# A change to a kernel

A Trainium2 kernel in Tile. Each change is traced through the code before it is run; then its result is given, and at the end why.

## The inputs

From the reference program:

~~~python
D_MODEL = 1024
BATCH = 1
SEQ = 1024
DEPTH = 1
HD = 64
QBLK = 128
A_GROUPS = 3
A_HEADS = 8
A_PATTERNS = ((128, 1), (512, 4), (2048, 16))
A_QKV_W = A_GROUPS * A_HEADS * HD
BRANCH_W = A_HEADS * HD
B_HEADS = 8
B_KV = 2
NSA_CMP_BLK = 32
NSA_CMP_STRIDE = 16
NSA_CMP_HIDDEN = 256
NSA_SEL_BLK = 64
NSA_N_SEL = 16
NSA_WINDOW = 512
C_HEADS = 8
C_KV = 2
C_WINDOW = 128
N_BRANCH = 3
DEEPNORM_ALPHA = (2 * DEPTH) ** 0.25
DEEPNORM_BETA = (8 * DEPTH) ** -0.25
LN_EPS = 1e-5
NEG = -1e30
FORCE_SCORE = 1e4
ATTN_SCALE = HD ** -0.5
IN_WIDTHS = (A_QKV_W, A_QKV_W, A_QKV_W, BRANCH_W,
             B_HEADS * HD, B_KV * HD, B_KV * HD, B_KV * HD, B_KV * HD, B_KV * HD, B_KV * HD,
             BRANCH_W, B_HEADS * 3,
             C_HEADS * HD, C_KV * HD, C_KV * HD, BRANCH_W,
             N_BRANCH * D_MODEL)
IN_COLS = sum(IN_WIDTHS)
kernel_name = "hybrid_dilated_nsa_swa_gated_deepnorm"
_drawn_inputs = setup_inputs
def setup_inputs(seed: int = 0) -> dict:
    key = jax.random.key(seed)
    ks = jax.random.split(key, 11)
    x = jax.random.normal(ks[0], (BATCH, SEQ, D_MODEL), jnp.float32)
    w_in = jax.random.normal(ks[1], (DEPTH, D_MODEL, IN_COLS), jnp.float32) * D_MODEL ** -0.5
    b_in = 0.02 * jax.random.normal(ks[2], (DEPTH, IN_COLS), jnp.float32)
    w_cmp1 = jax.random.normal(ks[3], (DEPTH, 2, NSA_CMP_BLK * HD, NSA_CMP_HIDDEN), jnp.float32) * (NSA_CMP_BLK * HD) ** -0.5
    w_cmp2 = jax.random.normal(ks[4], (DEPTH, 2, NSA_CMP_HIDDEN, HD), jnp.float32) * NSA_CMP_HIDDEN ** -0.5
    cmp_pos = 0.02 * jax.random.normal(ks[5], (DEPTH, 2, NSA_CMP_BLK, HD), jnp.float32)
    sinks = 0.5 * jax.random.normal(ks[6], (DEPTH, C_HEADS), jnp.float32)
    w_branch = jax.random.normal(ks[7], (DEPTH, N_BRANCH, BRANCH_W, D_MODEL), jnp.float32) * (BRANCH_W ** -0.5 * DEEPNORM_BETA)
    w_out = jax.random.normal(ks[8], (DEPTH, D_MODEL, D_MODEL), jnp.float32) * (D_MODEL ** -0.5 * DEEPNORM_BETA)
    ln_g = 1.0 + 0.02 * jax.random.normal(ks[9], (DEPTH, D_MODEL), jnp.float32)
    ln_b = 0.02 * jax.random.normal(ks[10], (DEPTH, D_MODEL), jnp.float32)
    return {"x": x, "w_in": w_in, "b_in": b_in, "w_cmp1": w_cmp1, "w_cmp2": w_cmp2,
            "cmp_pos": cmp_pos, "sinks": sinks, "w_branch": w_branch, "w_out": w_out,
            "ln_g": ln_g, "ln_b": ln_b}
def setup_inputs(seed=0):
    import zlib
    import numpy as np
    out = dict(_drawn_inputs(seed))
    spreads = {}
    factors = {'b_in': 8.0, 'cmp_pos': 64.0, 'sinks': 23.617, 'ln_g': 8.107, 'ln_b': 8.315}
    for name, (base, spread) in spreads.items():
        noise = np.random.default_rng([zlib.crc32(name.encode()), seed]).standard_normal(out[name].shape)
        drawn = base * np.exp(spread * noise) if base else spread * noise
        out[name] = __import__('jax').numpy.asarray(drawn.astype(out[name].dtype))
    for name, factor in factors.items():
        out[name] = (out[name] * factor).astype(out[name].dtype)
    return out
~~~

## The kernel

This version passes the check below. Parts that the changes do not touch are left out, as marked.

~~~python
from contextlib import ExitStack
import numpy as np
import concourse.bass as bass
import concourse.tile as tile
from concourse import mybir
from concourse._compat import with_exitstack
F32 = mybir.dt.float32
F32R = mybir.dt.float32r
AF = mybir.ActivationFunctionType
OP = mybir.AluOpType
PSUM = bass.MemoryType.PSUM
P = 128
S = 1024
D = 1024
KT = 8
NB = 8
BIG = 1.0e30
INIT = 3.0e38
ALPHA = 2.0 ** 0.25
EPS = 1e-5
SEL_W, CMP_W = 1024, 120
TILES = {}
# ... lines 23 to 31 left out
    TILES[_x] = _n
# ... lines 33 to 35 left out
        TILES[_x, _p] = _n
# ... lines 37 to 41 left out
NT = _n
# ... lines 43 to 46 left out
    at = dict(zip(names, np.concatenate([[0], np.cumsum(w)[:-1]])))
    cols = np.zeros((NT, P), np.int64)
    i = np.arange(P)
    for key, n in TILES.items():
        if isinstance(key, str):
            cols[n] = at[key] + i
        elif key[0] in ("aq", "ak", "av"):
# ... lines 54 to 82 left out
    rows = (p >= 31).astype(f)
    return np.concatenate([ident, rows, sel, far, cmp_, g1, g2, g0, c], axis=1)
C_ID, C_ROW, C_SEL = 0, 128, 129
C_A = C_SEL + SEL_W + P + CMP_W
C_C = C_A + 768
B_STRIP = SEL_W + P + CMP_W
NG, NH, NE, NPS = 23, 36, 4, 4
LAG_MID, LAG_BACK = 3.5, 2.0
NWOP = 9
C1, C2 = 2, 4
AHEAD, AHEAD_LAST, Y_FIRST = 2, 2, "b"
A_BR = dict(by_tile=1, wide=True)
C_BR = dict(by_tile=1)
NPR = 3
C_FIRST, B_FIRST = (2, 0), (5, 3)
A_FILL = {(0, 0): 1, (0, 2): 2, (0, 3): 3, (0, 4): 3, (0, 5): 1, (0, 6): 1, (0, 7): 1, (3, 5): 1, (3, 7): 1}
T_FILL = ((0, 1), (1, 1), (1, 1), (1, 2))
ORDER = {"c": ((0, 1, 2, 3), (4, 5, 6, 7)), "b": ((0, 1, 2, 3), (6, 7, 4, 5))}
@with_exitstack
def trunk(ctx: ExitStack, tc: tile.TileContext, xt, x, w, wg, bt, bv, bg, w1, w2, pos, sinks, wbr, wout,
          lng, lnb, const, out):
    nc = tc.nc
    a_slope = [float(2.0 ** (-8.0 * (i + 1) / 24)) for i in range(24)]
    b_slope = [float(2.0 ** -(i + 1)) for i in range(8)]
    cpool = ctx.enter_context(tc.tile_pool(name="cpool", bufs=1))
    dpsum = tc.tile_pool(name="psum", bufs=8, space=PSUM)
    psum = dpsum.__enter__()
    dram = ctx.enter_context(tc.tile_pool(name="dram", bufs=1, space=bass.MemoryType.DRAM))
    ident = cpool.tile([P, P], F32, name="ident")
    btile = cpool.tile([P, NT], F32, name="btile")
    sink = cpool.tile([P, 8], F32, name="sink")
    nsink = cpool.tile([P, 8], F32, name="nsink")
    gts = cpool.tile([P, 8, 24], F32, name="gts")
    rowm = cpool.tile([P, 1], F32, name="rowm")
    ydram, ystored = {}, {}
    hdram = {}
    def load(dst, src):
        nc.sync.dma_start(out=dst, in_=src)
    def store(dst, src):
        nc.sync.dma_start(out=dst, in_=src)
    free = {"act": 0.0, "dve": 0.0, "pool": 0.0, "now": 0.0}
    def busy(e, us):
        free[e] = max(free[e], free["now"]) + us
    def pick(**us):
        e = min(us, key=lambda k: max(free[k], free["now"]) + us[k])
        busy(e, us[e])
        return e
    def width(ap):
        return int(np.prod(ap.shape[1:])) / 1000.0
    def evac_copy(o, i):
        n = width(i)
        if pick(act=0.05 + 0.84 * n, dve=0.07 + 1.04 * n) == "act":
            nc.scalar.copy(o, i)
        else:
            nc.vector.tensor_copy(o, i)
    def high(o, i):
        n = width(i)
        if pick(act=0.1 + 0.84 * n, dve=0.07 + 0.53 * n) == "act":
            nc.scalar.copy(o, i)
        else:
            nc.vector.tensor_copy(o, i)
    def combine(op, o, a, b):
        n = width(a)
        e = nc.gpsimd if pick(dve=0.07 + 1.04 * n, pool=0.1 + 2.2 * n) == "pool" else nc.vector
        e.tensor_tensor(o, a, b, op=op)
    def split(o_hi, o_lo, i):
        high(o_hi, i)
        combine(OP.subtract, o_lo, i, o_hi.bitcast(F32))
    def mm3(ps, hi, lo, mh, ml, first, last):
        n = len(mh)
        for k in range(n):
            h, l = hi[:, k * P:(k + 1) * P], lo[:, k * P:(k + 1) * P]
            nc.tensor.matmul(ps, h, mh[k], start=(first and k == 0), stop=False, skip_group_check=True)
            nc.tensor.matmul(ps, h, ml[k], start=False, stop=False, skip_group_check=True)
            nc.tensor.matmul(ps, l, mh[k], start=False, stop=(last and k == n - 1), skip_group_check=True)
    XOPS = ("b11", "t4", "b22", "t3", "b21", "t2", "t1")
    dpool = tc.tile_pool(name="dpool", bufs=2)
    dp = dpool.__enter__()
    xh, xl = {}, {}
    for o in XOPS:
        xh[o] = [dp.tile([P, 512], F32R, name=f"xh_{o}{j}", bufs=1) for j in range(4)]
        xl[o] = [dp.tile([P, 512], F32R, name=f"xl_{o}{j}", bufs=1) for j in range(4)]
    pairs = [(("mg", 0, 0), ("mg", 0, 1)), (("mg", 0, 2), ("mg", 0, 3)), (("cq", 0), ("cq", 1)), (("cq", 2), ("cq", 3)), ("ck", "cv")]
    for p in (0, 2):
        for g in range(3):
            pairs += [((t, p, g), (t, p + 1, g)) for t in ("aq", "ak")]
# ... lines 169 to 172 left out
    for b in range(3):
        pairs += [(("mg", b, d), ("mg", b, d + 1)) for d in range(0, 8, 2) if b or d > 2]
    order = pairs[::-1]
    def weights(n1, n2):
        return dp.tile([P, 2, 1024], F32, tag="raw", name=f"w{n1}", bufs=2), n1, n2
    def wsplit(v, o, n, hi, lo, e):
        both = dp.tile([P, 2, 512], F32R, tag="wop", name=f"{o}_{n}", bufs=NWOP)
        hi[o], lo[o] = both[:, 0], both[:, 1]
        nc.scalar.copy(hi[o], v)
        e.tensor_sub(lo[o], v, hi[o].bitcast(F32))
    def w_sums(v, raw, e):
        v["a11"], v["a12"], v["a22"] = raw[:, 0, :512], raw[:, 0, 512:], raw[:, 1, 512:]
        e.tensor_add(v["s1"], raw[:, 1, :512], v["a22"])
        e.tensor_sub(v["s2"], v["s1"], v["a11"])
        e.tensor_sub(v["s4"], v["a12"], v["s2"])
        e.tensor_sub(v["s3"], v["a11"], raw[:, 1, :512])
    def xsplit(o, j, v):
        nc.scalar.copy(xh[o][j], v)
        nc.vector.tensor_sub(xl[o][j], v, xh[o][j].bitcast(F32))
    def two(tag, name, bufs):
        t_ = dp.tile([P, 2, 512], F32, tag=tag, name=name, bufs=bufs)
        return t_[:, 0], t_[:, 1]
    wgt = dp.tile([P, 4 * KT, 32], F32, tag="tm", name="wgt", bufs=3)[:, :KT]
    load(wgt, wg)
    gp = psum.tile([P, NB, 24], F32, tag="ps", name="gp")
    early = []
    def start_pair(k1, k2):
        raw, n1, n2 = weights(TILES[k1], TILES[k2])
        load(raw[:, 0], w[n1])
        u = {"raw": raw, "hi": {}, "lo": {}, "done": 0}
        u["ps"] = [psum.tile([P, 512], F32, tag="ps", name=f"de{n1}_{i}") for i in range(2)]
        for i, o in enumerate(("a11", "a12")):
            wsplit(raw[:, 0, i * 512:(i + 1) * 512], o, n1, u["hi"], u["lo"], nc.vector)
        early.append(u)
    ts = []
    def tsplits():
        j, v = ts.pop(0)
        for o in ("t2", "t1", "t3", "t4"):
            xsplit(o, j, v[o])
    for j in range(4):
        r = []
        for i in range(2):
            if 2 * j + i < 5:
                t_ = dp.tile([P, S], F32, tag="out", name=f"xr{i}{j}", bufs=5)
                load(t_, xt[j + 4 * i])
                r.append((t_[:, :512], t_[:, 512:]))
            else:
                t_ = dp.tile([P, 2, 512], F32, tag="wop", name=f"xr{i}{j}", bufs=NWOP)
# ... lines 221 to 234 left out
        nc.vector.tensor_sub(v["t1"], r[0][1], v["b11"])
        nc.vector.tensor_sub(v["t2"], v["b22"], v["t1"])
        nc.vector.tensor_sub(v["t3"], v["b22"], r[0][1])
        nc.vector.tensor_sub(v["t4"], v["b21"], v["t2"])
# ... lines 239 to 249 left out
        if j == 3:
            load(btile, bt)
            for i, (u, (k1, k2)) in enumerate(zip(early, order)):
# ... lines 253 to 256 left out
                u["ps"].append(psum.tile([P, 512], F32, tag="ps", name=f"de{TILES[k1]}_2"))
# ... lines 258 to 260 left out
    def small_setup():
        load(ident, const[:, C_ID:C_ID + P])
        load(rowm, const[:, C_ROW:C_ROW + 1])
        load(sink, sinks.to_broadcast([P, 8]))
        nc.vector.tensor_scalar(nsink, sink, -1.0, None, op0=OP.mult)
    def gates_b():
        bgb = dp.tile([P, 24], F32, tag="sel2", name="bgb", bufs=1)
        load(bgb, bg.to_broadcast([P, 24]))
        nc.vector.tensor_tensor(gts, gp, bgb[:, None, :].to_broadcast([P, 8, 24]), op=OP.add)
        nc.scalar.activation(gts, gts, AF.Tanh, scale=0.5)
        nc.vector.tensor_scalar(gts, gts, 0.5, 0.5, op0=OP.mult, op1=OP.add)
        nc.vector.tensor_scalar(gts[:, 0, 0:24:3], gts[:, 0, 0:24:3], rowm, None, op0=OP.mult)
    def stack(key, o):
        hi = [dp.tile([P, S], F32R, tag="out", name="hi", bufs=5) for s in range(2)]
        half_ = [(slice(0, 64), slice(64, 128)), (slice(64, 128), slice(0, 64))]
        if key[0] == "aq":
            def view(t):
                return t.rearrange("p (b i r) -> p b r i", b=8, r=4)
            for t, (a, b) in zip(hi, half_):
                to = t.rearrange("p (b r i) -> p b r i", b=8, r=4)
                nc.scalar.copy(to[a], view(o)[a])
                nc.vector.tensor_sub(to[b], view(o)[a], to[a].bitcast(F32))
            return hi
        if key[0] in ("bq", "cq"):
            for s, (t, (a, b)) in enumerate(zip(hi, half_)):
                c = -0.125 / b_slope[key[1] + 4 * s]
                nc.scalar.mul(t[a], o[a], c)
                nc.vector.scalar_tensor_tensor(t[b], o[a], c, t[a].bitcast(F32), op0=OP.mult, op1=OP.subtract)
            return hi
        lo = [o.bitcast(F32R), dp.tile([P, S], F32R, tag="out", name="lo", bufs=5)]
        for s in range(2):
            nc.scalar.copy(hi[s][half_[s][0]], o[half_[s][0]])
        for s in (1, 0):
            a, b = half_[s]
            nc.vector.tensor_copy(hi[s][b], hi[s][a].bitcast(F32))
            nc.vector.tensor_sub(lo[s][a], o[a], hi[s][a].bitcast(F32))
            nc.vector.tensor_copy(lo[s][b], lo[s][a].bitcast(F32))
        return hi + lo
    def early_sums(u, k1, c1):
        n1 = TILES[k1]
        u["c1"] = c1
        nc.scalar.copy(u["c1"], u["ps"][0])
        u["o1"] = dp.tile([P, S], F32, tag="out", name=f"o{n1}", bufs=5)
        nc.vector.scalar_tensor_tensor(u["o1"][:, :512], u["ps"][1], btile[:, n1:n1 + 1], u["c1"],
                                       op0=OP.add, op1=OP.add)
    def dense_pair(k1, k2, queue, u):
        n1, n2 = TILES[k1], TILES[k2]
        if u:
            raw, hi, lo = u["raw"], u["hi"], u["lo"]
        else:
            raw, hi, lo = weights(n1, n2)[0], {}, {}
            load(raw[:, 0], w[n1])
            load(raw[:, 1], w[n2])
        if k1[0] == "aq":
            nc.vector.tensor_scalar(raw, raw, -0.125, None, op0=OP.mult)
            b1, b2 = btq[:, n1:n1 + 1], btq[:, n2:n2 + 1]
        else:
            b1, b2 = btile[:, n1:n1 + 1], btile[:, n2:n2 + 1]
        v = u["v"] if u else dict(zip(("s1", "s2", "s3", "s4"), two("st", f"s12_{n1}", 2) + two("st", f"s34_{n1}", 2)))
        def split(o):
            wsplit(v[o], o, n1, hi, lo, nc.vector if u is early[0] else nc.gpsimd)
        if not u:
            v["a11"] = raw[:, 0, :512]
            split("a11")
            w_sums(v, raw, nc.vector)
        for o in ("s2", "s1", "s3", "a22") if u else ("s2", "s1", "a12", "s3", "s4", "a22"):
            split(o)
        ps = [u and i == 0 or psum.tile([P, 512], F32, tag="ps", name=f"dn{n1}_{i}") for i in range(5)]
        tm = dict(zip(("c1", "c5", "c2", "c3"), two("tm", f"c15{n1}", 3) + two("tm", f"c23{n1}", 3)))
        def prod(i, a, b, first, last):
            mm3(ps[i], hi[a], lo[a], xh[b], xl[b], first, last)
        o1 = u["o1"] if u else dp.tile([P, S], F32, tag="out", name=f"o{n1}", bufs=5)
        o2 = dp.tile([P, S], F32, tag="out", name=f"o{n2}", bufs=5)
        def half(o, h, key, src):
            r = fold(key)
            if r > 1:
                return (o.rearrange("p (r c) -> p c r", r=r)[:, h * 512 // r:(h + 1) * 512 // r],
                        src.rearrange("p (c r) -> p c r", r=r))
            return o[:, h * 512:(h + 1) * 512], src
        c1 = tm["c1"]
        if u:
            c1 = u["c1"]
# ... lines 343 to 355 left out
        if u:
            d = half(o1, 1, k1, ps[2])[0]
            nc.vector.tensor_add(d, d, half(o1, 1, k1, ps[2])[1])
        else:
            prod(0, "a12", "b21", False, True)
            d, e = half(o1, 0, k1, ps[0])
            nc.scalar.activation(d, e, AF.Identity, bias=b1, scale=1.0)
        prod(3, "s3", "t3", True, True)
        nc.vector.tensor_add(tm["c3"], ps[3], tm["c2"])
        d, e = half(o2, 1, k2, tm["c3"])
        nc.gpsimd.tensor_add(d, e, half(o2, 1, k2, tm["c5"])[1])
        if not u:
            prod(2, "s4", "b22", False, True)
            d, e = half(o1, 1, k1, ps[2])
            nc.vector.scalar_tensor_tensor(d, e, b1, half(o1, 1, k1, tm["c2"])[1], op0=OP.add, op1=OP.add)
        prod(4, "a22", "t4", True, True)
        d, e = half(o2, 0, k2, ps[4])
        nc.vector.scalar_tensor_tensor(d, e, b2, half(o2, 0, k2, tm["c3"])[1], op0=OP.add, op1=OP.add)
        for k, o in ((k1, o1), (k2, o2)):
            if k[0] in ("bq", "cq") or k in ("bsk", "bwk", "ck") or k[0] in ("aq", "ak") and k[2] == 0:
                parts = stack(k, o)
                hdram[k] = [dram.tile([P, S], F32, name=f"h{TILES[k]}_{i}") for i in range(len(parts))]
                for t_, h_ in zip(hdram[k], parts):
                    queue.dma_start(out=t_, in_=h_.bitcast(F32))
                continue
            if k in ("bsv", "bwv", "cv"):
                turning.append((k, o))
                continue
            if k[0] == "mg":
                nc.scalar.activation(o, o, AF.Tanh, scale=0.5)
            elif k[0] in ("ag", "bg", "cg"):
                t_ = dp.tile([P, S], F32, tag="out", name="gt", bufs=5)
                nc.scalar.activation(t_, o, AF.Tanh, scale=0.5)
                nc.vector.scalar_tensor_tensor(t_, t_, 1.0, o, op0=OP.add, op1=OP.mult)
                o = t_
            hdram[k] = dram.tile([P, S], F32, name=f"h{TILES[k]}")
            queue.dma_start(out=hdram[k], in_=o)
    def dense_values(g):
        ns = [TILES["av", p, g] for p in range(4)]
        raws = [weights(n, n)[0] for n in ns[::2]]
        for i, n in enumerate(ns):
            load(raws[i // 2][:, i % 2], w[n])
        bias = dp.tile([P, 2, 512], F32, tag="out", name=f"vb{g}", bufs=5)
        load(bias[:, 0], bv[g:g + 1].to_broadcast([P, 512]))
        nc.gpsimd.tensor_sub(bias[:, 1, :256], bias[:, 0, :256], bias[:, 0, 256:])
        b1, b2, b12 = [t_[:, None, :].to_broadcast([P, 2, 256]) for t_ in (
            bias[:, 0, :256], bias[:, 0, 256:], bias[:, 1, :256])]
        def big(tag, o, bufs, dt=F32):
            return dp.tile([P, 2, 512], dt, tag=tag, name=f"v{o}{g}", bufs=bufs)
        v = {"a11": raws[0][:, :, :512], "a12": raws[0][:, :, 512:], "a22": raws[1][:, :, 512:]}
        a21 = raws[1][:, :, :512]
        hi, lo = {}, {}
        def split(o):
            hi[o], lo[o] = big("wop", f"h{o}", NWOP, F32R), big("wop", f"l{o}", NWOP, F32R)
            nc.scalar.copy(hi[o], v[o])
            nc.gpsimd.tensor_sub(lo[o], v[o], hi[o].bitcast(F32))
        def prod(ps, a, b, first, last):
            for t_ in range(4):
                at = slice(t_ * P, t_ * P + P)
                to = ps[t_ // 2][:, t_ % 2 * 256:t_ % 2 * 256 + 256].rearrange("p (q d) -> p q d", q=2)
                for k in range(4):
                    c = slice(k * P, k * P + P)
                    for i, (x_, w_) in enumerate(((xh, hi), (xh, lo), (xl, hi))):
                        nc.tensor.matmul(to, x_[b][k][:, at], w_[a][:, :, c],
                                         start=(first and t_ % 2 == k == i == 0), stop=(last and k == 3 and i == 2),
                                         skip_group_check=True)
        def banks(i):
            return [psum.tile([P, 512], F32, tag="ps", name=f"vn{g}_{i}{j}") for j in range(2)]
        def flat(t_):
            return [t_[:, j].rearrange("p (t q) -> p t q", t=2) for j in range(2)]
        def block(t_):
            t_ = t_.rearrange("p q (t d) -> p t q d", t=4)
            return [t_[:, 2 * j:2 * j + 2] for j in range(2)]
        def four(t_):
            return [x_.rearrange("p t (q d) -> p t q d", q=2) for x_ in t_]
        def bank(ps):
            return [x_.rearrange("p (t q) -> p t q", t=2) for x_ in ps]
        def leave(m, c, t_):
            for q in range(2):
                k = "av", 2 * m + q, g
                if k not in hdram:
                    hdram[k] = dram.tile([S, P], F32, name=f"h{TILES[k]}")
                store(hdram[k][c * 512:(c + 1) * 512].rearrange("(t p) d -> p t d", p=P),
                      t_[:, q].rearrange("p (t d) -> p t d", d=P))
# ... lines 440 to 453 left out
        c12, c3 = big("tm", "c12", 3), big("tm", "c3", 3)
# ... lines 455 to 487 left out
        p4 = banks(4)
        prod(p4, "a22", "t4", True, True)
        o20 = big("out", "o20", 5)
        for o, i, c in zip(block(o20), four(bank(p4)), four(flat(c3))):
            nc.vector.tensor_add(o, i, c)
        leave(1, 0, o20)
    def fold(key):
        if key in ("bck", "bcv"):
            return 2
        return 4 if key[0] in ("aq", "ak") and key[2] > 0 else 1
    turning = []
    def to_tokens(k, vt):
        v = dp.tile([P, 8, P], F32, tag="out", name="vt", bufs=5)
        for h in range(2):
            tp = psum.tile([P, 4, P], F32, tag="ps", name="tv")
            for j in range(4):
                nc.tensor.transpose(tp[:, j], vt[:, (4 * h + j) * P:(4 * h + j + 1) * P], ident)
            evac_copy(v[:, 4 * h:4 * h + 4], tp)
        hdram[k] = dram.tile([P, S], F32, name=f"h{TILES[k]}")
        store(hdram[k], v.rearrange("p a b -> p (a b)"))
    small_setup()
    gates_b()
    kc = [cpool.tile([P, 64], F32R, name=f"kc{i}") for i in range(4)]
    vc = cpool.tile([P, 2, 64], F32, name="vc")
    nc.gpsimd.memset(vc, 0.0)
    btq = cpool.tile([P, NT], F32, name="btq")
    nc.vector.tensor_scalar(btq, btile, -0.125, None, op0=OP.mult)
    tsplits()
    c1 = two("tm", "c1", 3)
    for u, (k1, k2) in zip(early, order):
        early_sums(u, k1, c1[0])
        c1 = c1[1:]
    for i, (k1, k2) in enumerate(order):
# ... lines 521 to 527 left out
    def pool(name, **kw):
        pools[name] = tc.tile_pool(name=name, reuse_waits="tile", **kw)
        return pools[name].__enter__()
    def close(name):
        pools.pop(name).__exit__(None, None, None)
    psum = pool("apsum", bufs=2, space=PSUM)
    ap = pool("ab", bufs=2)
    def slot(name, dt=F32, shape=(P, 1024)):
        return ap.tile(list(shape), dt, tag="g", name=name, bufs=NG)
    def hslot(name, dt=F32, shape=(P, 512)):
        return ap.tile(list(shape), dt, tag="h", name=name, bufs=NH)
    def etile(n, name, i):
        return ap.tile([P, n], F32, tag=f"e{i}", name=name, bufs=NE)
    def small(n, tag):
        return ap.tile([P, n], F32, tag=tag, name=tag, bufs=8)
    def ps_s(shape, name):
        return psum.tile(shape, F32, tag="s", name=name, bufs=NPS)
    def ps_t(shape, name):
        return psum.tile(shape, F32, tag="tr", name=name, bufs=NPR)
    def ps_v(name):
        return psum.tile([P, 4, P], F32, tag="pv", name=name, bufs=8 - NPS - NPR)
    waiting = {"mid": [], "back": []}
    def drain(stage, left):
        q = waiting[stage]
        while q and sum(u[0] for u in q[1:]) >= left:
            u = q.pop(0)
            u[1 if stage == "mid" else 2]()
            if stage == "mid":
                waiting["back"].append(u)
                drain("back", LAG_BACK)
    def unit(us, front, mid, back):
        free["now"] += us
        front()
        waiting["mid"].append([us, mid, back])
        drain("mid", LAG_MID)
    def flush(n=0):
        while waiting["mid"] or waiting["back"]:
            q = waiting["mid" if waiting["mid"] else "back"]
            u = q.pop(0)
            if q is waiting["mid"]:
                u[1]()
                waiting["back"].append(u)
            else:
                u[2]()
            filled(n)
    def softmin(e, ps, strip, init, m, scale=1.0):
        busy("dve", 0.08 + 1.04 * width(e))
        nc.vector.tensor_tensor_reduce(e, ps, strip, scale, init, OP.add, OP.min, m)
    def expo(e, m, den):
        busy("act", 0.28 + 0.84 * width(e))
        nc.scalar.activation(e, e, AF.Exp, bias=m, scale=-1.0, accum_out=den)
    def scale_by(e, c):
        n = width(e)
        if pick(dve=0.13 + 0.53 * n, act=0.19 + 0.84 * n) == "dve":
            nc.vector.tensor_scalar(e, e, c, None, op0=OP.mult)
        else:
            nc.scalar.activation(e, e, AF.Copy, scale=c)
    def gated(key, pv, gate, cols, view=lambda t: t):
        n = cols.stop - cols.start
        h, c = divmod(cols.start, 512)
        y = hslot("y", shape=(P, n))
        busy("dve", 0.07 + 1.04 * n / 1000)
        nc.vector.tensor_mul(view(y), pv, view(gate))
        if (key, h) not in ydram:
            ydram[key, h] = dram.tile([P, 512], F32, name="y_%s%d_%d" % (*key, h))
        nc.gpsimd.dma_start(out=ydram[key, h][:, c:c + n], in_=y)
        ystored[key, h] = ystored.get((key, h), 0) + n
    def fetch_values(p, g):
        t, h = slot(f"av{p}{g}", shape=(P, 8, P)), hdram["av", p, g]
        if g:
            load(t.rearrange("p (c r) d -> p c (r d)", c=2), h.rearrange("(c p r) d -> p c (r d)", c=2, r=4))
        else:
            load(t, h.rearrange("(j p) d -> p j d", p=P))
        return t
    def fetch(key, t):
        load(t if len(t.shape) == 2 else t.rearrange("p a b -> p (a b)"), hdram[key])
        return t
    def branch_steps(br, out_tile, halves=(0, 1), ahead=AHEAD, wide=False, by_tile=0):
        bi = "abc".index(br)
        yh, yl, ws, wt = {}, {}, {}, {}
        def prepare_y(h, d):
            for p in range(4) if d == 0 else ():
                yr = hslot(f"yr{br}{p}")
                assert ystored[(br, p), h] == 512
                load(yr, ydram[(br, p), h])
                if wide:
                    both = slot(f"y{br}{p}", F32R, shape=(P, 2, 512))
                    yh[h, p], yl[h, p] = both[:, 0], both[:, 1]
                else:
                    yh[h, p], yl[h, p] = hslot(f"yh{br}{p}", F32R), hslot(f"yl{br}{p}", F32R)
                split(yh[h, p], yl[h, p], yr)
        def prepare(*hds):
            for part in (prepare_y, prepare_w) if br in Y_FIRST else (prepare_w, prepare_y):
                for h, d in hds:
                    part(h, d)
        def prepare_w(h, d):
            if h == halves[0] or not by_tile:
                raw = hslot(f"wr{br}{d}")
                ws[d] = hslot(f"wh{br}{d}", F32R), hslot(f"wl{br}{d}", F32R)
                load(raw, wbr[bi, d])
                split(*ws[d], raw)
            hi, lo = ws[d]
            th = hslot(f"th{br}{d}")
            load(th, hdram["mg", bi, d][:, h * 512:(h + 1) * 512])
            before = None
            if br != "a":
                before = hslot(f"ma{br}{d}")
                load(before, mdram[h, d])
            wt[h, d] = hi, lo, th, before
        def step(h, d):
            hi, lo, th, before = wt.pop((h, d))
            ps = psum.tile([P, 512], F32, tag="s", name="dbr", bufs=NPS)
            mm3(ps, hi, lo, [yh[h, p] for p in range(4)], [yl[h, p] for p in range(4)], True, True)
            m = hslot(f"m{br}{d}")
            busy("dve", 0.6)
            nc.vector.scalar_tensor_tensor(m, th, 1.0, ps, op0=OP.add, op1=OP.mult)
            if before is not None:
                combine(OP.add, m, m, before)
            out_tile(h, d, m)
        todo = [(h, d) for h in halves for d in range(8)]
        if by_tile:
            todo.sort(key=lambda hd: (hd[1] // by_tile, hd))
        return [(0, lambda: prepare(*todo[:ahead]))] + [
            (2.6, lambda i=i, hd=hd: (prepare(*todo[i + ahead:i + ahead + 1]), step(*hd))) for i, hd in enumerate(todo)]
    mdram = {}
    def spill(h, d, m):
        mdram[h, d] = dram.tile([P, 512], F32, name=f"m_{h}{d}")
        store(mdram[h, d], m)
    fill = []
    def filled(n=1):
        for _ in range(n):
            if fill:
                us, step = fill.pop(0)
                step()
                free["now"] += us
                for q in waiting.values():
                    if q:
                        q[-1][0] += us
    def compress_steps(which):
        w1s, d = {}, {}
        def tmp(name):
            return hslot(f"{name}{which}")
        def loads():
            h = hdram["bck" if which == 0 else "bcv"]
            d["k2"] = slot(f"k2{which}", shape=(P, 2, 512))
            for o in range(2):
                load(d["k2"][64 * o:64 * o + 64], h[:, 512 * o:512 * o + 512].rearrange("(s p) c -> p s c", s=2))
            d["pt"] = ap.tile([P, 16], F32, tag="pos", name=f"pos{which}", bufs=2)
            load(d["pt"], pos[which])
            for c in range(4):
                chunk(c)
        def chunk(c):
            w1s[c] = hslot(f"w1_{which}{c}", shape=(P, 2, 256))
            load(w1s[c], w1[which, c])
        def first(c):
            if c == 0:
                d["ph"] = ps_s([P, 256], f"ph{which}")
            if c + 4 < 8:
                chunk(c + 4)
            st = hslot("cst", shape=(P, 2, 126))
            for j in range(2):
                o = 2 * c + j
                i, to = d["k2"][:, :, o:o + 8 * 62 + 1:8], st[:, j].rearrange("p (s n) -> p s n", s=2)
                if pick(act=0.35, dve=0.25) == "act":
                    nc.scalar.activation(to, i, AF.Identity, bias=d["pt"][:, o:o + 1], scale=1.0)
                else:
                    nc.vector.tensor_scalar(to, i, d["pt"][:, o:o + 1], None, op0=OP.add)
            for j in range(2):
                nc.tensor.matmul(d["ph"][:126], st[:, j, :126], w1s[c][:, j], start=(c == 0 and j == 0),
                                 stop=(c == 7 and j == 1))
        def gelu():
            x1, x2, th = [tmp(n)[:126, :256] for n in ("cx", "cx2", "cth")]
            nc.scalar.copy(x1, d["ph"][:126])
            nc.vector.tensor_mul(x2, x1, x1)
            nc.vector.tensor_scalar(x2, x2, 0.044715, 1.0, op0=OP.mult, op1=OP.add)
            nc.vector.tensor_mul(x2, x2, x1)
            nc.scalar.activation(th, x2, AF.Tanh, scale=float(np.sqrt(2.0 / np.pi)))
            nc.vector.scalar_tensor_tensor(x1, th, 1.0, x1, op0=OP.add, op1=OP.mult)
            d["x1"] = x1
            d["wt"] = tmp("cw2")[:, :128].rearrange("p (a b) -> p a b", a=2)
            load(d["wt"], w2[which])
        def turn():
            tp = ps_t([P, 2, 126], "xtp")
            for c in range(2):
                nc.tensor.transpose(tp[:, c], d["x1"][:, c * P:(c + 1) * P], ident[:126, :126])
            d["hT"] = tmp("chT")[:, :252].rearrange("p (a b) -> p a b", a=2)
            nc.vector.tensor_copy(d["hT"], tp)
# ... lines 715 to 729 left out
        def second_v():
            hT, wt = d["hT"], d["wt"]
            po = ps_t([P, 2, 64], "pvc")
            for s in range(2):
                for c in range(2):
                    nc.tensor.matmul(po[64:127, s], hT[:, c, 63 * s:63 * s + 63], wt[:, c],
                                     start=(c == 0 and s == 0), stop=(c == 1), skip_group_check=True)
            nc.vector.tensor_scalar(vc[64:127], po[64:127], 0.5, None, op0=OP.mult)
        return [(0, loads)] + [(1.0, lambda c=c: first(c)) for c in range(8)] + [
            (0, gelu), (0.3, turn), (0.3, second_v if which else second_k)]
    def a_load(p):
        t = {g: [fetch((x, p, g), slot(f"{x}{p}{g}")) for x in ("aq", "ak")] for g in (1, 2)}
        t[0] = [a_near(p, 0)]
        for g in range(3):
            t[g].append(fetch_values(p, g))
        return t
    def a_near(p, h):
        ts = [hslot(f"a0_{p}{h}{i}") for i in range(6)]
        for t, src in zip(ts, hdram["aq", p, 0] + hdram["ak", p, 0]):
            load(t, src[:, h * 512:(h + 1) * 512])
        return [t.bitcast(F32R) for t in ts]
    def a_attention(p, t):
        strips = []
        for s in range(2):
            st = slot(f"ast{p}{s}", shape=(P, 768))
            h = 2 * p + s
            for i, g in enumerate((1, 2, 0)):
                nc.vector.tensor_scalar(st[:, 256 * i:256 * i + 256],
                                        con_a[:, 256 * i:256 * i + 256],
                                        a_slope[8 * g + h], None, op0=OP.mult)
            strips.append(st)
        u_, st = fetch(("ag", p), slot(f"ag{p}")), {}
        for b in range(NB):
            if b == 2:
                t[0].insert(1, a_near(p, 1))
            unit(1.6 + 0.1 * b, *a_unit(p, b, t, strips, u_, st))
            filled(A_FILL.get((p, b), 0))
    def a_unit(p, b, t, strips, gate, st):
        v0, (q1, k1, v1), (q2, k2, v2) = t[0][-1], t[1], t[2]
        v1, v2 = [v.rearrange("p (c r) d -> p r c d", r=4) for v in (v1, v2)]
# ... lines 770 to 831 left out
        def back():
# ... lines 833 to 843 left out
            for r in range(4):
                for i, v in enumerate((v1, v2)):
                    for c in range(nch):
                        for s in range(2):
                            nc.tensor.matmul(
                                pvn[64 * s:64 * s + 64, r], v[:, r, c, 64 * s:64 * s + 64],
                                u["pt"][s][i][:, :, c, 32 * r:32 * r + 32], start=False,
                                stop=(r == 3 and i == 1 and c == nch - 1), skip_group_check=True)
            cols = slice(512 * gb, 512 * gb + 512)
            gated(("a", p), pvn.rearrange("p r b i -> p b r i"), gate[:, cols], cols,
                  lambda t: t.rearrange("p (b i r) -> p b r i", b=4, r=4))
        return front, mid, back
    def stacked(key, s, h):
        t = hslot(f"{key[0]}{key[1]}{s}{h}")
        load(t, hdram[key][s][:, h * 512:(h + 1) * 512])
        return t.bitcast(F32R)
    def keys(key, first=None):
        n = 64 if first else 0
        ts = [slot(f"{key}{i}", shape=(P, 1024 + n)) for i in range(4)]
        for i, t in enumerate(ts):
            load(t[:, n:n + 1024], hdram[key][i])
            if first:
                nc.vector.tensor_copy(t[:, :n].bitcast(F32R), first[i])
        return [t.bitcast(F32R) for t in ts]
    def values(key):
        return fetch(key, slot(key, shape=(P, 8, P)))
    def scores(pss, qs, ks, b, c0, n):
        bl = slice(b % 4 * P, b % 4 * P + P)
        for s in range(2):
            for i in range(2):
                nc.tensor.matmul(pss[s], qs[s][:, bl], ks[2 * i + s][:, c0:c0 + n], start=(i == 0), stop=(i == 1))
    def halves(br, us, unit_of, first):
        for h in range(2):
            if (br, h) == ("b", 1):
                fill.extend(first_b)
            for pp in range(2):
                ps = (2 * pp, 2 * pp + 1)
                qs, gates = {}, {}
                for p in ps:
                    qs[p] = [stacked((br + "q", p), 0, h)]
                    gates[p] = hslot(f"{br}g{p}{h}")
                    qs[p].append(stacked((br + "q", p), 1, h))
                for p in ps:
                    load(gates[p], hdram[br + "g", p][:, h * 512:(h + 1) * 512])
                state = {}
                for j, b in enumerate(ORDER[br][h]):
                    for p in ps:
                        n, i = 16, 8 * pp + 2 * j + p % 2
                        if br == "c":
                            n, i = 32, 16 * h + i
                        if i >= first[h]:
                            filled(-(-len(fill) // (n - i)))
                        unit(us(b), *unit_of(p, b, qs[p], gates, state))
    def turned(state, b, s, c, w):
        g = c // w
        if (b, s, g) not in state:
            state[b, s, g] = (slot if w == 4 else hslot)("pt", shape=(P, w, 2, P))
        return state[b, s, g]
# ... lines 902 to 964 left out
        def mid():
            nfar = (near + far) // P
            for s in range(2):
                e1, e2 = u["e1"][s], u["e2"][s]
                units = [(e1, j * P) for j in range(b + 1)] + [(e2, j * P) for j in range(nfar)] + [(e2, tot - P)]
                for u0 in range(0, len(units), 4):
                    us = units[u0:u0 + 4]
                    tp = ps_t([P, 4, P], "btp")
                    for j, (e, k) in enumerate(us):
                        nc.tensor.transpose(tp[:, j], e[:, k:k + P], ident)
                    evac_copy(turned(state, b, s, u0, 4)[:, :len(us), p % 2], tp[:, :len(us)])
        def back():
            vs = [vse[:, j] for j in range(b + 1)]
            vs += [vwi[:, b + 1 - near // P + j] for j in range(near // P)]
            vs += [vwi[:, b - 4]] if far else []
            vs = [[v[:, :64], v[:, 64:]] for v in vs] + [[vc[:, 0], vc[:, 1]]]
            products(state, b, p, vs, 4, "b", gates)
# ... lines 982 to 1000 left out
        def mid():
            tp = ps_t([P, 2, 2, P], "ctp")
            for s in range(2):
                for j in range(nk):
                    nc.tensor.transpose(tp[:, s, j], u["e"][s][:, j * P:(j + 1) * P], ident)
            for s in range(2):
                evac_copy(turned(state, b, s, 0, 2)[:, :nk, p % 2], tp[:, s, :nk])
        def back():
            vs = [vcc[:, b + 1 - nk + j] for j in range(nk)]
            products(state, b, p, [[v[:, :64], v[:, 64:]] for v in vs], 2, "c", gates)
        return front, mid, back
    wo, ms = {}, {}
    def split_fixed(hi, lo, t):
        nc.scalar.copy(hi, t)
        nc.vector.tensor_sub(lo, t, hi.bitcast(F32))
    def out_weights(i):
        for k in range(KT):
            w, both = hslot(f"wo{k}{i}"), slot(f"wos{k}{i}", F32R, shape=(P, 2, 512))
            load(w, wout[k][:, i * 512:(i + 1) * 512])
            wo[k, i] = both[:, 0], both[:, 1]
            split_fixed(*wo[k, i], w)
            if i == 0:
                m = hslot(f"m{k}")
                load(m, mdram[0, k])
                ms[0, k] = hslot(f"mh0{k}", F32R), hslot(f"ml0{k}", F32R)
                split_fixed(*ms[0, k], m)
    def merged(h, d, m):
        ms[h, d] = hslot(f"mh{h}{d}", F32R), hslot(f"ml{h}{d}", F32R)
        split(*ms[h, d], m)
    late = []
    def block_out(b, n=(0, 0)):
        h, cm = b // 4, slice(b % 4 * P, b % 4 * P + P)
        c = slice(b * P, (b + 1) * P)
        cols = [slice(i * 512, (i + 1) * 512) for i in range(2)]
        xr, sq = etile(1024, f"xres{b}", 0), etile(1024, f"sq{b}", 0)
        load(xr, x[c, :])
        nc.scalar.mul(xr, xr, ALPHA)
        sm = small(12, "ln")
        sum0, sum1, shift, half_, q0, q1, mean, d, e, v, r, f = [sm[:, i:i + 1] for i in range(12)]
        for i, ch in enumerate(cols):
            ps = ps_s([P, 512], "do")
            for k in range(KT):
                (mh, ml), (hi, lo) = ms[h, k], wo[k, i]
                nc.tensor.matmul(ps, mh[:, cm], hi, start=(k == 0), stop=False)
                nc.tensor.matmul(ps, mh[:, cm], lo, start=False, stop=False)
                nc.tensor.matmul(ps, ml[:, cm], hi, start=False, stop=(k == KT - 1))
            nc.vector.scalar_tensor_tensor(xr[:, ch], ps, 0.25, xr[:, ch], op0=OP.mult, op1=OP.add,
                                           accum_out=(sum0, sum1)[i])
            if i == 0:
                nc.vector.tensor_scalar(shift, sum0, -2.0 / D, None, op0=OP.mult)
                nc.vector.tensor_scalar(half_, sum0, -1.0 / D, None, op0=OP.mult)
            nc.scalar.activation(sq[:, ch], xr[:, ch], AF.Square, bias=shift, scale=1.0, accum_out=(q0, q1)[i])
            if i == 0:
                nc.vector.tensor_scalar(e, q0, 0.25 / D, 0.25 * EPS, op0=OP.mult, op1=OP.add)
            filled(n[i])
        nc.vector.scalar_tensor_tensor(mean, sum1, -1.0 / D, half_, op0=OP.mult, op1=OP.add)
        nc.vector.tensor_sub(d, mean, shift)
        nc.vector.scalar_tensor_tensor(d, d, -0.25, d, op0=OP.mult, op1=OP.mult)
        nc.vector.tensor_add(e, e, d)
        nc.vector.scalar_tensor_tensor(v, q1, 0.25 / D, e, op0=OP.mult, op1=OP.add)
        nc.scalar.activation(r, v, AF.Sqrt)
        for ch in cols:
            nc.vector.scalar_tensor_tensor(sq[:, ch], xr[:, ch], mean, gb[:, ch], op0=OP.add, op1=OP.mult)
        nc.vector.reciprocal(f, r)
        nc.vector.scalar_tensor_tensor(f, v, f, r, op0=OP.mult, op1=OP.add)
        nc.vector.reciprocal(f, f)
        for ch in cols if b == NB - 1 else [slice(0, D)]:
            nc.vector.scalar_tensor_tensor(sq[:, ch], sq[:, ch], f, bb[:, ch], op0=OP.mult, op1=OP.add)
            late.append((out[c, ch], sq[:, ch]))
    def leave(n=0):
        while len(late) > n:
            store(*late.pop(0))
    con_a = slot("con_a", shape=(P, 768))
    load(con_a, const[:, C_A:C_A + 768])
    t = a_load(0)
    fill += compress_steps(0) + compress_steps(1)
    a_attention(0, t)
    con_c = ap.tile([P, 256], F32, name="con_c", bufs=1)
    load(con_c, const[:, C_C:C_C + 256])
    con_f = ap.tile([P, P + CMP_W], F32, name="con_f", bufs=1)
    load(con_f, const[:, C_SEL + SEL_W:C_SEL + B_STRIP])
    for p in range(1, 4):
        if p == 3:
            *fill[:], turn, second = fill
            first_a = branch_steps("a", spill, **A_BR)
            fill += first_a[:C1] + [turn] + first_a[C1:C2] + [second] + first_a[C2:]
        a_attention(p, a_load(p))
    kc_, vcc = keys("ck"), values("cv")
    halves("c", lambda b: 0.9, c_unit, C_FIRST)
    con_b = slot("con_b")
    load(con_b, const[:, C_SEL:C_SEL + SEL_W])
    kse, kwi = keys("bsk", kc), keys("bwk")
    vse, vwi = values("bsv"), values("bwv")
    fill += branch_steps("c", spill, **C_BR)
    first_b, last_b = branch_steps("b", spill, (0,)), branch_steps("b", merged, (1,), AHEAD_LAST, True)
    halves("b", lambda b: 0.7 + 0.35 * 2 * (min(b + 1, 5) + b + 1), b_unit, B_FIRST)
    filled(99)
    out_weights(0)
    flush()
    out_weights(1)
    gb, bb = slot("lng"), slot("lnb")
    load(gb, lng.to_broadcast([P, D]))
    load(bb, lnb.to_broadcast([P, D]))
    fill += last_b
    for b in range(4):
        block_out(b, T_FILL[b])
    filled(99)
    leave(1)
    for b in range(4, 8):
        block_out(b)
        leave(0 if b == 7 else 1)
    close("ab")
    close("apsum")
def build(arrays):
    import concourse.bacc as bacc
    nc = bacc.Bacc("TRN2", target_bir_lowering=False, num_devices=1)
    args = [nc.dram_tensor(f"in_{n}", a.shape, mybir.dt.from_np(a.dtype), kind="ExternalInput").ap()
            for n, a in arrays.items()]
    out = nc.dram_tensor("out_0", (S, D), F32, kind="ExternalOutput").ap()
    with tile.TileContext(nc, schedule_with_timeline_sim=True) as tc:
        trunk(tc, *args, out)
    return nc
# ... lines 1123 to 1149 left out
def kernel(**inputs):
    from concourse.bass_utils import run_bass_kernel_spmd
    arrays = layout(inputs)
    nc = build(arrays)
    r = run_bass_kernel_spmd(nc, [{f"in_{n}": a for n, a in arrays.items()}], core_ids=[0])
    return np.asarray(r.results[0]["out_0"]).reshape(1, S, D)
~~~

## The check

Each version is built for the chip and then run in the instruction-level simulator with its race detector on. The run must end, and the outputs must be finite and agree with the reference within bounds. A version can fail by a data race, a semaphore race, a deadlock, NaN or inf, wrong values, a read of memory that it has not written, or a refusal by the build. The simulator fills memory that was never written with NaN and refuses most reads of bytes that still belong to an earlier tile. Tile gives a tile its slot at its first write; tiles of one tag take their slots in the order in which the code first writes them, while other ready work may be reordered; a deadlock over slots is found when the kernel is built.

## Change 1, to the kernel above

~~~diff
--- before.py
+++ after.py
@@ -86,7 +86,7 @@
 C_A = C_SEL + SEL_W + P + CMP_W
 C_C = C_A + 768
 B_STRIP = SEL_W + P + CMP_W
-NG, NH, NE, NPS = 23, 36, 4, 4
+NG, NH, NE, NPS = 22, 33, 4, 4
 LAG_MID, LAG_BACK = 3.5, 2.0
 NWOP = 9
 C1, C2 = 2, 4
@@ -95,7 +95,9 @@
 C_BR = dict(by_tile=1)
 NPR = 3
 C_FIRST, B_FIRST = (2, 0), (5, 3)
-A_FILL = {(0, 0): 1, (0, 2): 2, (0, 3): 3, (0, 4): 3, (0, 5): 1, (0, 6): 1, (0, 7): 1, (3, 5): 1, (3, 7): 1}
+A_FILL = {(0, 0): 3, (0, 1): 1, (0, 2): 2, (0, 3): 3, (0, 4): 3, (0, 5): 1, (0, 6): 1, (0, 7): 2, (3, 5): 1, (3, 7): 1}
+A_FILL.update({(1 + i // 8, i % 8): 1 for i in range(14)})
+NFIRST = 3
 T_FILL = ((0, 1), (1, 1), (1, 1), (1, 2))
 ORDER = {"c": ((0, 1, 2, 3), (4, 5, 6, 7)), "b": ((0, 1, 2, 3), (6, 7, 4, 5))}
 @with_exitstack
@@ -155,10 +157,14 @@
             nc.tensor.matmul(ps, h, mh[k], start=(first and k == 0), stop=False, skip_group_check=True)
             nc.tensor.matmul(ps, h, ml[k], start=False, stop=False, skip_group_check=True)
             nc.tensor.matmul(ps, l, mh[k], start=False, stop=(last and k == n - 1), skip_group_check=True)
-    XOPS = ("b11", "t4", "b22", "t3", "b21", "t2", "t1")
+    XOPS = ("b11", "b22", "t3", "b21", "t2", "t1")
+    kept = tc.tile_pool(name="kept", bufs=1, side="right")
+    kpool = kept.__enter__()
     dpool = tc.tile_pool(name="dpool", bufs=2)
     dp = dpool.__enter__()
     xh, xl = {}, {}
+    xh["t4"] = [kpool.tile([P, 512], F32R, name=f"xh_t4{j}", bufs=1) for j in range(4)]
+    xl["t4"] = [kpool.tile([P, 512], F32R, name=f"xl_t4{j}", bufs=1) for j in range(4)]
     for o in XOPS:
         xh[o] = [dp.tile([P, 512], F32R, name=f"xh_{o}{j}", bufs=1) for j in range(4)]
         xl[o] = [dp.tile([P, 512], F32R, name=f"xl_{o}{j}", bufs=1) for j in range(4)]
@@ -323,8 +329,14 @@
             v["a11"] = raw[:, 0, :512]
             split("a11")
             w_sums(v, raw, nc.vector)
+        put_off = not u and (k1[0] == "mg" or k1[0] in ("bg", "cg"))
         for o in ("s2", "s1", "s3", "a22") if u else ("s2", "s1", "a12", "s3", "s4", "a22"):
-            split(o)
+            if o != "a22" or not put_off:
+                split(o)
+            elif (k1, k2) in order[-2:]:
+                ready[k2] = [kstrip(f"l{x}{n2}", 512, F32R) for x in "hl"]
+                nc.scalar.copy(ready[k2][0], v["a22"])
+                nc.gpsimd.tensor_sub(ready[k2][1], v["a22"], ready[k2][0].bitcast(F32))
         ps = [u and i == 0 or psum.tile([P, 512], F32, tag="ps", name=f"dn{n1}_{i}") for i in range(5)]
         tm = dict(zip(("c1", "c5", "c2", "c3"), two("tm", f"c15{n1}", 3) + two("tm", f"c23{n1}", 3)))
         def prod(i, a, b, first, last):
@@ -368,9 +380,13 @@
             prod(2, "s4", "b22", False, True)
             d, e = half(o1, 1, k1, ps[2])
             nc.vector.scalar_tensor_tensor(d, e, b1, half(o1, 1, k1, tm["c2"])[1], op0=OP.add, op1=OP.add)
-        prod(4, "a22", "t4", True, True)
-        d, e = half(o2, 0, k2, ps[4])
-        nc.vector.scalar_tensor_tensor(d, e, b2, half(o2, 0, k2, tm["c3"])[1], op0=OP.add, op1=OP.add)
+        if put_off:
+            later[k2] = dram.tile([P, 512], F32, name=f"l{n2}")
+            queue.dma_start(out=later[k2], in_=tm["c3"])
+        else:
+            prod(4, "a22", "t4", True, True)
+            d, e = half(o2, 0, k2, ps[4])
+            nc.vector.scalar_tensor_tensor(d, e, b2, half(o2, 0, k2, tm["c3"])[1], op0=OP.add, op1=OP.add)
         for k, o in ((k1, o1), (k2, o2)):
             if k[0] in ("bq", "cq") or k in ("bsk", "bwk", "ck") or k[0] in ("aq", "ak") and k[2] == 0:
                 parts = stack(k, o)
@@ -381,15 +397,17 @@
             if k in ("bsv", "bwv", "cv"):
                 turning.append((k, o))
                 continue
+            at = slice(512 if k in later else 0, S)
+            o = o[:, at]
             if k[0] == "mg":
                 nc.scalar.activation(o, o, AF.Tanh, scale=0.5)
             elif k[0] in ("ag", "bg", "cg"):
-                t_ = dp.tile([P, S], F32, tag="out", name="gt", bufs=5)
+                t_ = dp.tile([P, S], F32, tag="out", name="gt", bufs=5)[:, at]
                 nc.scalar.activation(t_, o, AF.Tanh, scale=0.5)
                 nc.vector.scalar_tensor_tensor(t_, t_, 1.0, o, op0=OP.add, op1=OP.mult)
                 o = t_
             hdram[k] = dram.tile([P, S], F32, name=f"h{TILES[k]}")
-            queue.dma_start(out=hdram[k], in_=o)
+            queue.dma_start(out=hdram[k][:, at], in_=o)
     def dense_values(g):
         ns = [TILES["av", p, g] for p in range(4)]
         raws = [weights(n, n)[0] for n in ns[::2]]
@@ -496,6 +514,9 @@
             return 2
         return 4 if key[0] in ("aq", "ak") and key[2] > 0 else 1
     turning = []
+    later, ready = {}, {}
+    def kstrip(name, n, dt=F32):
+        return kpool.tile([P, n], dt, tag="ks", name=name, bufs=4)
     def to_tokens(k, vt):
         v = dp.tile([P, 8, P], F32, tag="out", name="vt", bufs=5)
         for h in range(2):
@@ -663,6 +684,49 @@
                 for q in waiting.values():
                     if q:
                         q[-1][0] += us
+    def late_steps():
+        keys_ = sorted(later, key=lambda k: (k not in ready, k[0] != "mg" or k[1] > 0, k[0] == "mg", k[1:]))
+        parts = {}
+        def prepare(k):
+            n = TILES[k]
+            c = hslot(f"lc{n}")
+            load(c, later[k])
+            if k in ready:
+                parts[k] = *ready[k], c
+                return
+            raw, hi, lo = hslot(f"lr{n}"), hslot(f"lh{n}", F32R), hslot(f"ll{n}", F32R)
+            load(raw, w[n][:, 512:])
+            nc.scalar.copy(hi, raw)
+            busy("act", 0.6)
+            nc.gpsimd.tensor_sub(lo, raw, hi.bitcast(F32))
+            parts[k] = hi, lo, c
+        def step(k):
+            hi, lo, c = parts.pop(k)
+            ps = ps_s([P, 512], "dl")
+            mm3(ps, hi, lo, xh["t4"], xl["t4"], True, True)
+            n = TILES[k]
+            busy("dve", 0.6)
+            busy("act", 0.6)
+            nc.vector.scalar_tensor_tensor(c, ps, btile[:, n:n + 1], c, op0=OP.add, op1=OP.add)
+            t_ = c
+            if k[0] == "mg":
+                nc.scalar.activation(c, c, AF.Tanh, scale=0.5)
+            else:
+                t_ = hslot(f"lt{n}")
+                nc.scalar.activation(t_, c, AF.Tanh, scale=0.5)
+                busy("dve", 0.6)
+                nc.vector.scalar_tensor_tensor(t_, t_, 1.0, c, op0=OP.add, op1=OP.mult)
+            store(hdram[k][:, :512], t_)
+        def both(i):
+            if i + 1 < len(keys_) and i + 1 > len(ready):
+                prepare(keys_[i + 1])
+            step(keys_[i])
+        def begin():
+            for k in keys_[:len(ready)]:
+                prepare(k)
+        steps = [(2.7, lambda i=i: both(i)) for i in range(len(keys_))]
+        n = len(ready)
+        return [(0, begin)] + steps[:n] + [(0, lambda: prepare(keys_[n]))] + steps[n:]
     def compress_steps(which):
         w1s, d = {}, {}
         def tmp(name):
@@ -737,9 +801,10 @@
             nc.vector.tensor_scalar(vc[64:127], po[64:127], 0.5, None, op0=OP.mult)
         return [(0, loads)] + [(1.0, lambda c=c: first(c)) for c in range(8)] + [
             (0, gelu), (0.3, turn), (0.3, second_v if which else second_k)]
-    def a_load(p):
+    def a_load(p, also=lambda: None):
         t = {g: [fetch((x, p, g), slot(f"{x}{p}{g}")) for x in ("aq", "ak")] for g in (1, 2)}
         t[0] = [a_near(p, 0)]
+        also()
         for g in range(3):
             t[g].append(fetch_values(p, g))
         return t
@@ -751,7 +816,7 @@
     def a_attention(p, t):
         strips = []
         for s in range(2):
-            st = slot(f"ast{p}{s}", shape=(P, 768))
+            st = kstrip(f"ast{p}{s}", 768) if p else slot(f"ast{p}{s}", shape=(P, 768))
             h = 2 * p + s
             for i, g in enumerate((1, 2, 0)):
                 nc.vector.tensor_scalar(st[:, 256 * i:256 * i + 256],
@@ -859,14 +924,14 @@
         return t.bitcast(F32R)
     def keys(key, first=None):
         n = 64 if first else 0
-        ts = [slot(f"{key}{i}", shape=(P, 1024 + n)) for i in range(4)]
+        ts = [xp.tile([P, 1024 + n], F32, name=f"{key}{i}", bufs=1) if first else slot(f"{key}{i}") for i in range(4)]
         for i, t in enumerate(ts):
             load(t[:, n:n + 1024], hdram[key][i])
             if first:
                 nc.vector.tensor_copy(t[:, :n].bitcast(F32R), first[i])
         return [t.bitcast(F32R) for t in ts]
     def values(key):
-        return fetch(key, slot(key, shape=(P, 8, P)))
+        return fetch(key, slot(key, shape=(P, 8, P)) if key == "cv" else xp.tile([P, 8, P], F32, name=key, bufs=1))
     def scores(pss, qs, ks, b, c0, n):
         bl = slice(b % 4 * P, b % 4 * P + P)
         for s in range(2):
@@ -1073,7 +1138,8 @@
     con_a = slot("con_a", shape=(P, 768))
     load(con_a, const[:, C_A:C_A + 768])
     t = a_load(0)
-    fill += compress_steps(0) + compress_steps(1)
+    late_ = late_steps()
+    fill += late_[:NFIRST] + compress_steps(0) + late_[NFIRST:] + compress_steps(1)
     a_attention(0, t)
     con_c = ap.tile([P, 256], F32, name="con_c", bufs=1)
     load(con_c, const[:, C_C:C_C + 256])
@@ -1085,6 +1151,8 @@
             first_a = branch_steps("a", spill, **A_BR)
             fill += first_a[:C1] + [turn] + first_a[C1:C2] + [second] + first_a[C2:]
         a_attention(p, a_load(p))
+    kept.__exit__(None, None, None)
+    xp = pool("extra", bufs=1, side="right")
     kc_, vcc = keys("ck"), values("cv")
     halves("c", lambda b: 0.9, c_unit, C_FIRST)
     con_b = slot("con_b")
@@ -1109,11 +1177,12 @@
     for b in range(4, 8):
         block_out(b)
         leave(0 if b == 7 else 1)
+    close("extra")
     close("ab")
     close("apsum")
 def build(arrays):
     import concourse.bacc as bacc
-    nc = bacc.Bacc("TRN2", target_bir_lowering=False, num_devices=1)
+    nc = bacc.Bacc("TRN2", target_bir_lowering=False, num_devices=1, dynamic_dma_scratch_size=4096)
     args = [nc.dram_tensor(f"in_{n}", a.shape, mybir.dt.from_np(a.dtype), kind="ExternalInput").ap()
             for n, a in arrays.items()]
     out = nc.dram_tensor("out_0", (S, D), F32, kind="ExternalOutput").ap()
~~~

### Trace

1. Hunks in order.
- `NG` goes 23→22 and `NH` 36→33. `A_FILL` is denser, and `NFIRST = 3`.
- A right-side pool `kept` holds `xh["t4"]`, `xl["t4"]` (8 tiles of 2048 B) and tag "ks" (4 slots). `t4` leaves `XOPS`.
- `dense_pair`: for non-early "mg", "bg", "cg" pairs the product a22·t4 is put off. `tm["c3"]` goes to DRAM `later[k2]`, and only columns 512: of `hdram[k2]` are stored.
- For `order[-2:]` the a22 split is kept in "ks" tiles.
- `late_steps` finishes columns :512, using tags "h" and "s".
- `a_load` gains an unused hook. Strips for p>0 move to "ks".
- `kept` closes after branch a's attention. Pool `extra` then takes the `bsk` keys and the values `bsv`, `bwv`.
- The DMA scratch becomes 4096 B.

2. Is the algebra intact? Before, the first half of `o2` was `ps[4] + b2 + c3`. `fold` gives 1 for these keys, so no permutation is involved. Now `step` does `scalar_tensor_tensor(c, ps, btile[:, n:n + 1], c, ...)`, with `c` loaded from `later[k]`. The weight is `w[n][:, 512:]` with n = `TILES[k2]`, which is what `raw[:, 1, 512:]` held. `mm3` gets the same four `t4` tiles. The same tanh and, for gates, `(t+1)*c` follow, and the result goes to `hdram[k][:, :512]`. The values agree.

3. Does anything read the unwritten half of `o2` or "gt"? `o = o[:, at]` with `at = slice(512, S)` confines the activation, the multiply and the DMA to columns 512–1023. Those are written by `nc.gpsimd.tensor_add(d, e, ...)` for half 1. "ag" is not in `later`, so its `at` is the whole row and its full `fetch` is served. `ps[4]` is created but not written when put off; with the slot given at first write, it takes no bank.

4. Is every late store issued before its reader? The pairs list has 12 "mg" pairs. `early` can hold at most two, since `c1` has two views and each early pair takes 3 banks beside `gp`. Lines 169–172 are left out; two pairs each of "bg" and "cg" would give 14 late keys. `late_` is then 1+14+1 = 16 and fill is 16+24 = 40.
- p=0 takes 3+1+2+3+3+1+1+2 = 16: `begin`, two ready steps, 12 of `compress_steps(0)`, one prepare.
- p=1 takes 8 late steps. p=2 takes 6: the last 4 late steps and two of `compress_steps(1)`.
- At p=3 ten remain, ending in turn and second, so `*fill[:], turn, second = fill` unpacks as intended.
All late stores precede branch a's "mg" loads and the c and b gate loads. DRAM tiles carry the dependency.

5. Do the "ks" slots cycle? The slots hold h/l of mg(0,3), then of mg(0,1). Their last readers are the two ready steps, run by `filled(3)` at (0,0). Strips for p=1 and p=2 reuse them, and p=3 reuses those of p=1. Each reader precedes in code. The strips' readers lie in `a_unit`, partly left out; `softmin` takes the strip with the scores. A use in a delayed `mid` or `back` after `kept.__exit__` is not shown.

6. Space. `kept` is 8·2048 + 4·3072 = 28672 B. Dense phase: `t4` merely moves, and the 12288 B of "ks" equals the scratch saving 16384−4096, so the net is 0. Attention phase: "g" was 23·4352 (the 1088-wide keys) = 100096, now 22·4096 = 90112; "h" drops 6144; scratch drops 12288. The saving is 9984+6144+12288 = 28416 against 28672: 256 B more. `extra` needs 4·4352 + 2·4096 = 25600, below 28672. The total depends on "e" and small tiles in left-out lines. With two e tags of about 4096 and 3072 B, about 3.6 KB of `cpool`, 2 KB of constants and the visible small tiles, the old total is near 208.7 KB of about 212,800 B. The extra 256 B then appears to fit, but this is not exact.

7. Can 33 "h" slots lock in half 0 of b, with branch c as fill? It has 17 steps, two per unit from i=5. At i=8 the live tiles are 16 yh/yl, 4 weight halves (d=2, 3), 2 th, 2 before, 4 q, 2 new gates and 2 old gates whose `back` is pending: 32. Step 5 prepares th (33) and before (34), then m (35). Code order alone overflows.

8. Correction of step 7's reading: code order is not the limit. Step 5 is (1, 2), the last reader of the d=2 weights. Its matmuls need only those, y and an "s" bank, all available, so they may run first and free 2 slots. Then th 33, minus 2, before 32, m 33: exactly enough. Step 6 prepares (0, 4): 30 live, raw, hi, lo reach 33, raw goes, th 33, before is short. Step 7's matmuls need only d=3 weights, y and an "s" bank behind unit 8's score tiles; they free two. The visible lines give no "h" need in between, but `b_unit` is partly left out.

9. The tail, `last_b` beside `ms`. At step 3: 16 `ms[0]`, 6 `ms[1]`, 8 prepared = 30. raw, hi, lo reach 33; raw leaves; th 33; step 3's matmuls free two; before and m reach 33; th and before go before mh and ml. At step 4 there are 32. Its own matmuls free two, and block 3's second column, which needs no "h" tile, frees all 16 of `ms[0]`. This closes by counting.

10. "g": branch b loses `kse`, `vse`, `vwi` (6 slots) against one slot removed. Branch a for p>0 loses two strips against one. p=0 has con_a, 4 q/k, 3 values, 2 strips, gate and k2 = 12 visible of 22; the rest is in `a_unit`.

11. Engines and pools. GpSimd touches only SBUF in the new `tensor_sub` lines. Late matmuls write one 512-column bank, and VectorE evacuates it; the Trainium skill (PSUM) limits a matmul to one bank, which holds. `kept` and `extra` sit on the right and do not cross the left stack. The smaller scratch serves GpSimd DMAs with at most 128 contiguous rows; the skill's descriptor swizzle gives 9 descriptors a side per engine for such a transfer, which is small.

12. Weighing. The algebra and the half-column writes close on printed lines; the issue order closes with two pairs each of "bg" and "cg" in the left-out lines. The riskiest access is the "h" tag at 33 slots, closed by the matmuls that free the weights before `m`. What remains is the 256 B and the hidden uses in `a_unit` and `b_unit`. The forecast is a pass, with a slot deadlock as the likeliest alternative.

Verdict before the run: it passes the check (chance of passing: 73 in 100).

### Result

The version passed the check.

## Why change 1 passed

A near version deadlocked:

~~~text
DeadlockException: Deadlock detected!
Tile yb1_15272 (needed by I-15273, InstTensorCopy from kernel.py::143) is waiting for a slot of tag 'g' of pool 'ab' (bufs=19); all of that tag's slots are held by lnb_15200, lng_15199, wos00_15006, wos01_15160, wos10_15017, wos11_15165, wos20_15028, wos21_15170, wos30_15039, wos31_15175, wos40_15050, wos41_15180, wos50_15061, wos51_15185, wos60_15072, wos61_15190, wos70_15083, wos71_15195, yb0_15267.
If the tiles on a line above must be live at the same time, raise bufs= for their tag or give some of them another tag.
  line 1220, in kernel: nc = build(arrays)
  line 1187, in build: with tile.TileContext(nc, schedule_with_timeline_sim=True) as tc:
~~~

From that version to this one:

~~~diff
--- before.py
+++ after.py
@@ -87,5 +87,5 @@
 C_C = C_A + 768
 B_STRIP = SEL_W + P + CMP_W
-NG, NH, NE, NPS = 19, 36, 4, 4
+NG, NH, NE, NPS = 22, 33, 4, 4
 LAG_MID, LAG_BACK = 3.5, 2.0
 NWOP = 9
@@ -334,5 +334,5 @@
             if o != "a22" or not put_off:
                 split(o)
-            elif False:
+            elif (k1, k2) in order[-2:]:
                 ready[k2] = [kstrip(f"l{x}{n2}", 512, F32R) for x in "hl"]
                 nc.scalar.copy(ready[k2][0], v["a22"])
@@ -925,5 +925,5 @@
     def keys(key, first=None):
         n = 64 if first else 0
-        ts = [slot(f"{key}{i}", shape=(P,1024+n)) for i in range(4)]
+        ts = [xp.tile([P, 1024 + n], F32, name=f"{key}{i}", bufs=1) if first else slot(f"{key}{i}") for i in range(4)]
         for i, t in enumerate(ts):
             load(t[:, n:n + 1024], hdram[key][i])
@@ -932,5 +932,5 @@
         return [t.bitcast(F32R) for t in ts]
     def values(key):
-        return fetch(key, slot(key, shape=(P, 8, P)))
+        return fetch(key, slot(key, shape=(P, 8, P)) if key == "cv" else xp.tile([P, 8, P], F32, name=key, bufs=1))
     def scores(pss, qs, ks, b, c0, n):
         bl = slice(b % 4 * P, b % 4 * P + P)
@@ -1152,4 +1152,6 @@
             fill += first_a[:C1] + [turn] + first_a[C1:C2] + [second] + first_a[C2:]
         a_attention(p, a_load(p))
+    kept.__exit__(None, None, None)
+    xp = pool("extra", bufs=1, side="right")
     kc_, vcc = keys("ck"), values("cv")
     halves("c", lambda b: 0.9, c_unit, C_FIRST)
@@ -1176,7 +1178,7 @@
         block_out(b)
         leave(0 if b == 7 else 1)
+    close("extra")
     close("ab")
     close("apsum")
-    kept.__exit__(None, None, None)
 def build(arrays):
     import concourse.bacc as bacc
~~~

The tightest place visible in tag "g" is the tail. `out_weights(0)` and `out_weights(1)` each take eight `slot(f"wos{k}{i}", ...)` tiles, and `gb, bb = slot("lng"), slot("lnb")` add two. Blocks 4 to 7 still read all 18.

`fill += last_b` then runs branch b's half 1 with `wide` set to `True`, so `prepare_y` takes four more through `both = slot(f"y{br}{p}", ...)`. None of the 18 can be released first: blocks 4 to 7 need `ms[1, k]`, which `merged` makes from those y tiles. The demand is 16 + 2 + 4 = 22. `NG, NH, NE, NPS = 22, 33, 4, 4` meets it with no slot spare; the kernel before the change had 23.

The near version has `NG` 19. Its message lists exactly those 18 holders plus `yb0_15267`, with `yb1_15272` waiting for a twentieth. The deciding rule, that a tile waits until its tag has a free slot, comes from the message.

The byte room for 22 comes at least partly from moving the 1088-wide keys out of "g": a slot shrinks from 4352 to 4096 B. `xp` takes those keys and `bsv`, `bwv` after `kept` closes. The near deadlock is found while building, so no program results.

On a chip. No chip run of this version is shown, and a pass in the simulator leaves that open.

The trace in hindsight. The forecast was right, but its reasons missed the tightest "g" place. Step 10 looked at "g" only in branches a and b; step 9 counted the tail only for "h". Neither counted 16 wos + lng + lnb + 4 wide y tiles = 22 against 22. Step 12 then called "the "h" tag at 33 slots" the riskiest; "g" has no spare slot either, and it is where the near run locked.

Step 7's "two per unit from i=5" holds only through i=10: `-(-len(fill) // (n - i))` gives one step per unit from i=11, which leaves its count at i=8 unchanged. The 16 calls at p=0, the 256 B growth and the counts of 32 and 33 recount correctly.

Step 6's total near 208.7 KB was an estimate, and steps 5, 8 and 10 leaned on left-out `a_unit` and `b_unit` lines. The pass settles that space suffices and that "h" at 33 does not lock.

To carry over. When a change lowers `bufs` of a shared tag, count its live tiles in every phase, the tail included. Here the fixed output weights, `lng`, `lnb` and the wide y tiles together needed all 22 "g" slots.
